# A change to a kernel

A Trainium2 kernel in Tile. Each change is traced through the code before it is run; then its result is given, and at the end why.

## The inputs

From the reference program:

~~~python
D_MODEL = 1024
BATCH = 1
SEQ = 512
DEPTH = 2
GRID_W = 64
CTX_LEN = 256
N_Q_HEADS = 8
N_KV_HEADS = 2
GQA_GROUP = N_Q_HEADS // N_KV_HEADS
HEAD_DIM = 128
ATTN_WIDTH = N_Q_HEADS * HEAD_DIM
KV_WIDTH = N_KV_HEADS * HEAD_DIM
ROPE_THETA = 10000.0
ROPE_FREQS = HEAD_DIM // 4
Q_BLOCK = 128
ATTN_SCALE = 1.0 / math.sqrt(HEAD_DIM)
GMLP_WIDTH = D_MODEL
GMLP_GROUPS = 4
GMLP_GROUP_DIM = GMLP_WIDTH // GMLP_GROUPS
CHUNK = 128
CONV_WIDTH = D_MODEL
CONV_KERNEL = 31
CONV_PAD = CONV_KERNEL // 2
N_BRANCHES = 3
D_FF = 4 * D_MODEL
EPS = 1e-6
Q_OFF = 0
K_OFF = Q_OFF + ATTN_WIDTH
V_OFF = K_OFF + KV_WIDTH
GU_OFF = V_OFF + KV_WIDTH
GV_OFF = GU_OFF + GMLP_WIDTH
CG_OFF = GV_OFF + GMLP_WIDTH
GATE_OFF = CG_OFF + 2 * CONV_WIDTH
IN_COLS = GATE_OFF + N_BRANCHES * D_MODEL
DEPTH_2 = 1
HEAD_DIM_2 = 64
GDN_HEADS = 6
GDN_CONV = 4
GDN_CHUNK = 64
GDN_WIDTH = GDN_HEADS * HEAD_DIM_2
NSA_HEADS = 6
NSA_KV_HEADS = 2
NSA_GROUP = NSA_HEADS // NSA_KV_HEADS
CMP_LEN = 32
WINDOW = 512
def setup_inputs(seed=0):
    out = dict(first_inputs(seed))
    for name, value in second_inputs(seed + 1).items():
        if name != "x":
            out[name + "_2"] = value
    return out
def setup_inputs(seed=0):
    import zlib
    import numpy as np
    out = dict(_drawn_inputs(seed))
    spreads = {}
    factors = {'ctx': 4.208,
     'q_norm_g': 8.0,
     'k_norm_g': 8.0,
     'conv_b': 7.147,
     'conv_norm_b': 8.0,
     'norm_mix_2': 5.479,
     'gdn_norm_2': 8.0,
     'nsa_q_norm_2': 8.0,
     'nsa_k_norm_2': 8.0,
     'cmp_pos_2': 6.276,
     'norm_ffn_2': 4.411}
    for name, (base, spread) in spreads.items():
        noise = np.random.default_rng([zlib.crc32(name.encode()), seed]).standard_normal(out[name].shape)
        drawn = base * np.exp(spread * noise) if base else spread * noise
        out[name] = __import__('jax').numpy.asarray(drawn.astype(out[name].dtype))
    for name, factor in factors.items():
        out[name] = (out[name] * factor).astype(out[name].dtype)
    return out
~~~

## The kernel

This version passes the check below. Parts that the changes do not touch are left out, as marked.

~~~python
import math
from contextlib import ExitStack
import numpy as np
import concourse.bass as bass
import concourse.tile as tile
from concourse import mybir
F32 = mybir.dt.float32
F32R = mybir.dt.float32r
AF = mybir.ActivationFunctionType
ALU = mybir.AluOpType
AX = mybir.AxisListType.X
PSUM = bass.MemoryType.PSUM
DRAM = bass.MemoryType.DRAM
P = 128
D = 1024
KT = 8
S = 512
NCTX = 256
EPS = 1e-6
CW = 256
Q0, K0, V0, GU0, GV0, CG0, CG1, GA0, GG0, GC0 = (
    0, 1024, 1280, 1536, 2560, 3584, 4608, 5632, 6656, 7680)
PC_MIXPRE, PC_MIXPOST, PC_FFPRE, PC_FFPOST, PC_CB, PC_CNG, PC_CNB, PC_GN = range(0, 64, 8)
PC_QN, PC_KN, PC_CONV, PC_ADAB = 64, 65, 66, 314
# ... lines 25 to 28 left out
K2_N = sum(math.prod(w) for _, w in K2)
class FM:
    def __init__(self, b, n, T, dt, name, new=None):
        self.b, self.n, self.T, self.dt, self.name = b, n, T, dt, name
# ... lines 33 to 43 left out
        self.fm, self.c0, self.c1, self.T = fm, c0, c1, c1 - c0
# ... lines 45 to 48 left out
        self.tiles, self.T = tiles, S
# ... lines 50 to 52 left out
NB = {"n": 5, "e": 2, "wr": 4, "wh": 4, "wl": 4, "gl": 3, "sm": 32, "t": 51}
class Parts:
    def __init__(self, b, n, T, dt, name, new=None):
        self.T = T
# ... lines 57 to 61 left out
        self.name, self.T, self.nt, self.ctx = name, T, T // P, ctx
        self.halves = HALVES if T == S else ((0, T),)
def advance(g, n=1):
    for _ in range(n):
# ... lines 66 to 73 left out
class Builder:
    def __init__(self, es, tc, I):
        self.tc, self.nc, self.I = tc, tc.nc, I
# ... lines 77 to 79 left out
        self.cp = ent(tc.tile_pool(name="cp", bufs=1))
        self.wp = ent(tc.tile_pool(name="wp", bufs=2))
        self.sp = ent(tc.tile_pool(name="sp", bufs=4))
        self.tp = ent(tc.tile_pool(name="tp", bufs=NB["t"]))
        self.dp = ent(tc.tile_pool(name="dp", bufs=1, space=DRAM))
# ... lines 85 to 88 left out
    def nm(self, name):
        self.uid += 1
        return f"{name}_{self.uid}"
    def fy(self, name, dt=F32):
        return self.xp.tile([P, S], dt, tag="fy", bufs=self.nfy, name=self.nm(name))
    def t(self, name, dt=F32):
        return self.tp.tile([P, S], dt, tag="t", name=self.nm(name))
    def n(self, name, T=S, dt=F32):
        return self.sp.tile([P, S], dt, tag="n", bufs=NB["n"], name=self.nm(name))[:, 0:T]
    def e(self, name, T=S, dt=F32):
        return self.sp.tile([P, S], dt, tag="e", bufs=NB["e"], name=self.nm(name))[:, 0:T]
    def psum(self, name="g"):
        return self.ps.tile([P, 512], F32, tag="g", bufs=4, name=self.nm(name))
    def psum2(self, name="s"):
        if self.ps_y:
            return self.ps.tile([P, 512], F32, tag="y", bufs=4, name=self.nm(name))
        return self.ps.tile([P, 1024], F32, tag="s2", bufs=2, name=self.nm(name))
    def small(self, n, name="sm"):
        return self.sp.tile([P, 24], F32, tag="sm", bufs=NB["sm"], name=self.nm(name))[:, 0:n]
# ... lines 108 to 122 left out
    def keeping(self, load, passes=2, num=KT):
        kept = {}
        def run(number):
            n = NB["wh"] if number < passes - 1 else 0
# ... lines 127 to 136 left out
    def wload(self, ap, n=KT * P):
        nc = self.nc
        raw = self.wp.tile([P, KT * P], F32, tag="wr", bufs=NB["wr"], name=self.nm("wr"))[:, 0:n]
        nc.sync.dma_start(raw, ap)
        hi = self.wp.tile([P, KT * P], F32R, tag="wh", bufs=NB["wh"], name=self.nm("wh"))[:, 0:n]
        lo = self.wp.tile([P, KT * P], F32R, tag="wl", bufs=NB["wl"], name=self.nm("wl"))[:, 0:n]
        nc.scalar.copy(hi, raw)
        self.wcount += 1
        eng = nc.gpsimd if self.pool_share and self.wcount % self.pool_share == 0 else nc.vector
        eng.tensor_tensor(lo, raw, hi.bitcast(F32), ALU.subtract)
        return hi, lo
    def wload_t(self, ap):
        nc, r = self.nc, []
        raw = self.wp.tile([P, KT * P], F32, tag="wr", bufs=NB["wr"], name=self.nm("wr"))
        nc.sync.dma_start(raw, ap)
        for u in range(2):
            hi, lo = self.t("wth", F32R), self.t("wtl", F32R)
            self.split(raw[:, u * S:(u + 1) * S], hi, lo)
# ... lines 155 to 161 left out
    def gemm(self, ps, W, act, n=P, ks=range(KT), first=0, last=KT - 1):
        for k in ks:
            w = W[k] if len(W) == KT else [w[:, k * n:(k + 1) * n] for w in W]
            self.mm3(ps, w, [x.k(k) for x in act], k == first, k == last)
# ... lines 166 to 177 left out
    def colsum(self, acc, T, ps=None):
# ... lines 179 to 182 left out
    def rsqrt(self, ss, n, scale, post=None, rows=P):
        nc = self.nc
        v = self.small(n)[0:rows]
        nc.vector.tensor_scalar(v, ss, scale, EPS, op0=ALU.mult, op1=ALU.add)
        r = self.small(n)[0:rows]
        nc.gpsimd.tensor_tensor(r, v, self.mhalf[0:rows].to_broadcast([rows, n]), ALU.pow)
        if post is not None:
            r2 = self.small(n)[0:rows]
            nc.vector.tensor_scalar(r2, r, post, None, op0=ALU.mult)
            return r2
        return r
    def bcast(self, col, T, ps=None):
# ... lines 195 to 199 left out
    def add_sq(self, acc, src, k, tile, eng=None):
# ... lines 201 to 203 left out
        else:
            sq = tile("sq", acc.shape[1])
            nc.scalar.activation(sq, src, AF.Square)
            (eng or nc.gpsimd).tensor_tensor(acc, acc, sq, ALU.add)
    def row_scale(self, acc, T):
        return self.rsqrt(self.colsum(acc, T), T // P, 1.0 / D)
    def norm_apply(self, x, T, bc, A, B, hi, lo, ks=range(KT)):
        nc = self.nc
        for k in ks:
# ... lines 213 to 215 left out
            if B is None:
                nc.scalar.activation(hi.k(k), u, AF.Copy, scale=A[:, k:k + 1])
                nc.gpsimd.tensor_scalar(f, u, A[:, k:k + 1], 1.0, op0=ALU.mult, op1=ALU.mult)
            else:
                nc.scalar.activation(hi.k(k), u, AF.Identity, scale=A[:, k:k + 1], bias=B[:, k:k + 1])
                nc.gpsimd.tensor_scalar(f, u, A[:, k:k + 1], B[:, k:k + 1], op0=ALU.mult, op1=ALU.add)
            nc.vector.tensor_tensor(lo.k(k), f, hi.k(k).bitcast(F32), ALU.subtract)
    def new_act(self, T, name, n=KT):
# ... lines 224 to 232 left out
        T = dram.shape[1] // KT
# ... lines 234 to 238 left out
    def store_half(self, x, dram, i):
        T = dram.shape[1] // KT
        dst = dram.rearrange("p (k t) -> p k t", t=T)
        for k, t in x.tiles.items():
            self.nc.sync.dma_start(dst[:, 2 * k:2 * k + 2, i * 256:i * 256 + 256],
# ... lines 244 to 248 left out
        nc, I = self.nc, self.I
        self.mhalf = self.cp.tile([P, 1], F32, name="mhalf")
        nc.vector.memset(self.mhalf, -0.5)
        self.ones = self.cp.tile([P, 1], F32, name="ones")
        nc.vector.memset(self.ones, 1.0)
        self.ident = self.cp.tile([P, P], F32, name="ident")
        nc.sync.dma_start(self.ident, I["ident"])
        self.c2 = self.cp.tile([P, 91], F32, name="c2")
        nc.sync.dma_start(self.c2, I["c2"])
        self.nm2 = self.c2[:, 75:91]
    def setup_layers(self, pool):
        nc, I = self.nc, self.I
        self.lp = pool
        self.cc = pool.tile([P, 2 * KT], F32, name="cc")
        nc.sync.dma_start(self.cc, I["cc"])
        sc = pool.tile([P, 2 * KT], F32, name="scc")
        nc.scalar.activation(sc, self.cc, AF.Silu)
        self.st = pool.tile([P, KT, 32], F32, name="adast")
        nc.vector.memset(self.st, 0.0)
        nc.vector.tensor_copy(self.st[:, :, 0:2], sc.rearrange("p (k v) -> p k v", v=2))
        self.pcol, self.mod, self.wsT, self.bsb = [], [], {}, {}
        for l in range(2):
            pc = pool.tile([P, PC_N], F32, name=f"pcol{l}")
            nc.sync.dma_start(pc, I["pcol"][l])
            self.pcol.append(pc)
            self.mod.append(pool.tile([P, 12, 2, 4], F32, name=f"mod{l}"))
    def setup_rope(self):
        nc, I, pool = self.nc, self.I, self.lp
        self.cos = pool.tile([P, S], F32, name="cos")
        self.sin = pool.tile([P, S], F32, name="sin")
        nc.sync.dma_start(self.cos, I["cos"])
        nc.sync.dma_start(self.sin, I["sin"])
    def setup_gmlp(self, l):
        nc, I, pool = self.nc, self.I, self.xp
        ws = pool.tile([P, 4, P], F32, tag="wsT", bufs=1, name=self.nm("wsT"))
        nc.sync.dma_start(ws, I["gmlp_wsT"][l])
        self.wsT[l] = ws
        bb = pool.tile([P, 4, P], F32, tag="bsb", bufs=1, name=self.nm("bsb"))
        nc.sync.dma_start(bb.rearrange("p a b -> p (a b)"),
                          I["gmlp_bs"][l].rearrange("a b -> (a b)").partition_broadcast(P))
        self.bsb[l] = bb
    def ada_jobs(self, l, c0, c1):
        nc = self.nc
        jobs = []
        v = {}
        def chunk(c, g):
# ... lines 295 to 301 stand in the diff
                    nc.tensor.matmul(v[c][r], self.st[:, 2 * g + u, :], raw[:, (2 * u + h) * CW:(2 * u + h + 1) * CW],
                                     start=(g == 0), stop=(g == 3))
        def row(c):
            r = self.lp.tile([P, CW], F32, tag="adarow", bufs=2, name=self.nm("adarow"))
            nc.vector.tensor_copy(r, v[c])
            v[c] = r
        def end(c):
            ps = self.psum("adat")[:, 0:CW]
            for b in range(2):
                nc.tensor.transpose(ps[:, b * P:(b + 1) * P], v[c][:, b * P:(b + 1) * P], self.ident)
            pv = ps.rearrange("p (b u h x) -> p h b u x", b=2, u=2, h=2)
            pc = self.pcol[l][:, PC_ADAB + 4 * c:PC_ADAB + 4 * c + 4]
            for x in range(2):
                dst = self.mod[l][:, c, x, :]
                for h in range(2):
                    nc.vector.tensor_reduce(dst[:, 2 * h:2 * h + 2], pv[:, h, :, :, x], AX, ALU.add)
                nc.vector.tensor_add(dst, dst, pc)
            del v[c]
        for c in range(c0, c1):
            for g in range(4):
                jobs.append(lambda c=c, g=g: chunk(c, g))
                if g == 1 and c > c0:
# ... lines 324 to 329 stand in the diff
        nc = self.nc
        r = self.lp.tile([P, KT], F32, tag=f"fold{s}_{i}", bufs=2, name=self.nm(name))
        g = self.pcol[l][:, pc:pc + KT].rearrange("p (a b) -> p a b", b=4)
        nc.vector.scalar_tensor_tensor(r.rearrange("p (a b) -> p a b", b=4), self.vec(l, i, s),
                                       1.0 if plus_one else 0.0, g, op0=ALU.add, op1=ALU.mult)
        return r
    def shift(self, l, s, i, name):
        r = self.lp.tile([P, KT], F32, tag=f"shift{s}_{i}", bufs=2, name=self.nm(name))
        self.nc.vector.tensor_copy(r.rearrange("p (a b) -> p a b", b=4), self.vec(l, i, s))
        return r
    def win(self, l, c0):
        return self.wload(self.I["w_in"][l, c0 // P, 0])
    def win_tok(self, l, c0):
        return self.wload_tok(self.I["w_in_t"][l, (c0 - GV0) // CW if c0 >= GV0 else 4])
    def rope(self, ps, T, t0, g):
        nc = self.nc
        a = self.n("ra", T)
        nc.scalar.activation(a, ps, AF.Copy, scale=g)
        r = self.n("rr", T)
        nc.scalar.activation(r[0:64], ps[64:128], AF.Copy, scale=g[64:128])
        nc.scalar.activation(r[64:128], ps[0:64], AF.Copy, scale=g[0:64])
        nc.vector.tensor_mul(a, a, self.cos[:, t0:t0 + T])
        nc.gpsimd.tensor_tensor(r, r, self.sin[:, t0:t0 + T], ALU.mult)
        nc.vector.tensor_add(a, a, r)
        return a
    def kv(self, st, l, h, c0, c1):
        nc, T = self.nc, c1 - c0
        hv = [Cols(x, c0, c1) for x in h]
        g = self.pcol[l][:, PC_KN:PC_KN + 1]
        K, V = self.new_act(T, "k" + st.name, 2), self.new_act(256, "v" + st.name, T // P)
        pend = []
        for m in range(2):
            ps = self.psum("k")[:, :T]
            self.gemm(ps, self.win(l, K0 + m * P), hv)
            sq = self.n("ksq", T)
            nc.scalar.activation(sq, ps, AF.Square)
            if st.ctx:
                a = self.n("ka", T)
                nc.scalar.activation(a, ps, AF.Copy, scale=g)
            else:
                a = self.rope(ps, T, c0, g)
            pend.append((a, sq))
            self.tick()
        W = self.win_tok(l, V0)
        for j in range(T // P):
# ... lines 375 to 377 left out
            if j == 0:
                ss = [self.colsum(sq, T) for _, sq in pend]
# ... lines 380 to 386 left out
    def attention(self, st, l, h, kvs, fill=()):
        nc, T, nqp = self.nc, st.T, st.nt // 2
        g = self.pcol[l][:, PC_QN:PC_QN + 1]
# ... lines 390 to 394 left out
        def project(hd, part):
            if part == 0:
# ... lines 397 to 415 left out
        def scores(hd, qp):
            q, rq = qs[hd]
            Ps = []
            for qt in (2 * qp, 2 * qp + 1):
# ... lines 420 to 423 left out
                mx = self.small(1)
                nc.vector.tensor_reduce(mx, s[:, :W], AX, ALU.max)
                nb = self.small(1)
                nc.vector.tensor_scalar(nb, mx, rq[:, qt:qt + 1], -1.0, op0=ALU.mult, op1=ALU.mult)
                p = self.xp.tile([P, 768], F32, tag="p", bufs=4, name=self.nm("p"))
                sm = self.small(1)
                nc.scalar.activation(p[:, :W], s[:, :W], AF.Exp, bias=nb, scale=rq[:, qt:qt + 1], accum_out=sm)
                rc = self.small(1)
                nc.vector.reciprocal(rc, sm)
                nc.gpsimd.tensor_scalar(p[:, :W], p[:, :W], rc, 1.0, op0=ALU.mult, op1=ALU.mult)
                Ps.append(p)
            work[hd, qp] = Ps
        def turn(hd, qp):
            Ps = work[hd, qp]
            PT = []
            for kp in range(nk // 2):
# ... lines 440 to 446 left out
                PT.append(pt)
# ... lines 448 to 461 left out
        for t in range(first, n + lv):
            if 0 <= t < n:
                scores(*units[t])
            hd, part = divmod(t + 2 * nqp, nqp)
            if nqp == 2:
                if 0 <= hd < 8:
                    project(hd, part)
                if part == 0 and 0 <= hd - 1 < 8:
# ... lines 470 to 488 left out
    def branch(self, st, l, h, act, wname, gate0, merged, ahead, out=None):
        nc, T = self.nc, st.T
# ... lines 491 to 499 left out
        for k in range(KT):
# ... lines 501 to 504 left out
            else:
                nc.vector.tensor_mul(sg.k(k), pb, sg.k(k))
                nc.gpsimd.tensor_tensor(merged.k(k), merged.k(k), sg.k(k), ALU.add)
# ... lines 508 to 512 left out
    def gmlp(self, st, l, h):
        nc, T = self.nc, st.T
        gv = [[self.t("gv") for _ in range(2)] for _ in range(st.nt)]
        ss = [self.small(4) for _ in range(st.nt)]
        for c in range(4):
            W = self.win_tok(l, GV0 + c * CW)
            for j in range(st.nt):
# ... lines 520 to 522 left out
                dst = gv[j][c // 2][:, o:o + CW]
                nc.scalar.activation(dst, ps, AF.Gelu_apprx_tanh)
                junk = self.e("junk", CW)
                nc.scalar.activation(junk, dst, AF.Square, accum_out=ss[j][:, c:c + 1])
                self.tick(0.5)
        for j in range(st.nt):
            s1 = self.small(1)
            nc.vector.tensor_reduce(s1, ss[j], AX, ALU.add)
            rs = self.rsqrt(s1, 1, 1.0 / D)
            for x in range(2):
                nc.gpsimd.tensor_scalar(gv[j][x], gv[j][x], rs, 1.0, op0=ALU.mult, op1=ALU.mult)
        act = self.new_act(T, "g")
        pend = None
        def finish(k, u):
# ... lines 537 to 542 left out
            nc.vector.scalar_tensor_tensor(v.rearrange("p (a b) -> p a b", b=P),
                                           sv.rearrange("p (a b) -> p a b", b=P),
                                           self.pcol[l][:, PC_GN + k:PC_GN + k + 1], bs,
                                           op0=ALU.mult, op1=ALU.add)
            nc.gpsimd.tensor_tensor(u, u, v, ALU.mult)
# ... lines 548 to 559 left out
    def conv_jobs(self, st, l, h, Y):
        nc, T = self.nc, st.T
        pc = self.pcol[l]
        jobs = []
        for k in range(KT):
            gls = []
            def proj(k=k, gls=gls):
                gl = self.xp.tile([P, S + 30], F32, tag="gl", bufs=NB["gl"], name=self.nm("gl"))
# ... lines 568 to 576 left out
                gls.append(gl)
            jobs.append(proj)
            for j in range(31):
                def tap(k=k, j=j, gls=gls):
                    w = pc[:, PC_CONV + j * KT + k:PC_CONV + j * KT + k + 1]
                    src = gls[0][:, j:j + T]
                    if j == 0:
                        nc.vector.tensor_scalar(Y.k(k), src, w, pc[:, PC_CB + k:PC_CB + k + 1],
                                                op0=ALU.mult, op1=ALU.add)
                    else:
                        nc.vector.scalar_tensor_tensor(Y.k(k), src, w, Y.k(k), op0=ALU.mult, op1=ALU.add)
                jobs.append(tap)
        order = [jobs[0], jobs[32]]
        for k in range(KT):
            order += jobs[32 * k + 1:32 * k + 32]
            if k + 2 < KT:
                order.append(jobs[32 * (k + 2)])
        return order
    def conv_act_jobs(self, st, l, Y, act):
        nc, T = self.nc, st.T
        pc = self.pcol[l]
# ... lines 598 to 604 left out
        def center():
            mu = self.small(st.nt)
            nc.vector.tensor_scalar(mu, self.colsum(v["ss"], T), 1.0 / D, None, op0=ALU.mult)
# ... lines 608 to 619 left out
        def apply(k):
            nc.vector.tensor_mul(Y.k(k), Y.k(k), v["bc"])
            nc.scalar.activation(Y.k(k), Y.k(k), AF.Silu, scale=pc[:, PC_CNG + k:PC_CNG + k + 1],
# ... lines 623 to 630 left out
    def acc(self, T, name="acc"):
        return self.sp.tile([P, 256], F32, tag="acc", bufs=4, name=self.nm(name))[:, 0:T]
# ... lines 633 to 639 left out
    def chain_jobs(self, y, T, acc, G, x, A, B, hv, done=None):
# ... lines 641 to 644 left out
        def b():
            bc = self.bcast(v["r"], T)
            v["acc"] = self.acc(T, "xacc")
            for k in range(KT):
                u = self.n("ru", T)
                nc.vector.tensor_mul(u, y.k(k), bc)
                nc.vector.scalar_tensor_tensor(x.k(k), u, G[:, k:k + 1], x.k(k), op0=ALU.mult, op1=ALU.add)
# ... lines 652 to 660 left out
    def spread(self, jobs, units):
        self.flush_bg()
        self.bg = list(jobs)
        self.bg_rate = len(self.bg) / units + 1e-6 if units else 1.0
    def mixer(self, st, l, h, kvs, early=(), jobs=lambda: ()):
        nc, T = self.nc, st.T
        with self.tc.tile_pool(name=f"mx{st.name}{l}", bufs=1) as self.xp:
# ... lines 668 to 689 left out
        def rest():
            self.spread(jobs(), 7.0 if st.ctx else None)
# ... lines 692 to 695 left out
    def ff(self, sts, hs, w1, w2, pre, tail, after, jobs=()):
# ... lines 697 to 707 left out
        def up(k, W, si, c0, c1):
# ... lines 709 to 715 left out
            for (hi, a, b), _ in parts:
                o = slice(a, b) if q < 3 else slice(0, 256)
                nc.scalar.activation(hi.k(k)[:, o], r[:, a - c0:b - c0], AF.Square)
            nc.gpsimd.tensor_tensor(r, r, r, ALU.mult)
            for (hi, a, b), (lo, _, _) in parts:
                o = slice(a, b) if q < 3 else slice(0, 256)
                nc.vector.tensor_tensor(lo.k(k)[:, o], r[:, a - c0:b - c0], hi.k(k)[:, o].bitcast(F32), ALU.subtract)
        def down(q, hid, k, W, si, c0, c1, acc=None, first=False):
# ... lines 724 to 728 left out
            else:
                self.gemm(ps, W, [seg(x) for x in hid[si]], ks=range(KT)[::-1], first=KT - 1, last=0)
# ... lines 731 to 741 left out
        for n, (c0, c1) in enumerate(HALVES):
# ... lines 743 to 748 left out
            if n == 0:
                self.spread(jobs, 45.0)
        def last(passes):
# ... lines 752 to 758 left out
        for q in range(4):
            for si in [list(range(len(sts)))] if q < 3 else [[s] for s in range(len(sts))][::-1]:
# ... lines 761 to 765 left out
                if q == 3 and si != [0]:
                    last([(si[0], 0, sts[si[0]].T)])
# ... lines 768 to 776 left out
        last([(0, *c) for c in HALVES])
# ... lines 778 to 780 left out
    def first_block(self):
        nc, I = self.nc, self.I
# ... lines 783 to 785 left out
        jobs = self.ada_jobs(0, 0, 4)
        for j in jobs[:-1]:
            j()
        ci = self.load_x(I["ctxT"], NCTX, "ci")
        rs = {}
        def stats(s, x, T):
            acc = self.n("acc", T)
            for k in range(KT):
                self.add_sq(acc, x.k(k), k, self.n, nc.vector)
            r = self.row_scale(acc, T)
            rs[s] = self.lp.tile([P, T // P], F32, name=f"rs{s}")
            nc.vector.tensor_copy(rs[s], r)
        stats(1, ci, NCTX)
        jobs[-1]()
        self.setup_rope()
        h, kvs = {}, []
        for l in range(2):
            last = l == 1
            A = [self.fold(l, s, 1, PC_MIXPRE, True, "A") for s in range(2)]
            B = [self.shift(l, s, 0, "B") for s in range(2)]
            if not last:
                h[1] = self.new_act(NCTX, "hc")
                self.norm_apply(ci, NCTX, self.bcast(rs[1], NCTX), A[1], B[1], *h[1])
                del ci
                kvc = self.kv(sc, l, h[1], 0, NCTX)
                self.pool_share = 2
                xs = {}
                def more():
                    xs["x"] = self.load_x(I["xT"], S, "xi")
                    return [lambda: stats(0, xs["x"], S)]
                mg = self.mixer(sc, l, h[1], [kvc], jobs=more)
                xi = xs.pop("x")
                self.pool_share = 0
                h[0] = self.new_act(S, "hx")
                self.spread(self.norm_jobs(xi, S, rs[0], A[0], B[0], h[0]), 7.0)
                y = FM(self, KT, NCTX, F32, "yc")
                self.run_bg()
                for k in range(KT):
                    ps = self.psum("woc")[:, :NCTX]
                    self.gemm(ps, self.wload(I["w_out"][l, k, 0]), mg)
                    nc.scalar.copy(y.k(k), ps)
                    self.tick()
                self.flush_bg()
                self.store_x(y, dram["yc"])
                del xi, y
                kvs = [self.kv(sx, l, h[0], *c) for c in HALVES] + [kvc]
            late = {}
            h2, sts = [], [sx]
            def context():
                late["G1"] = [self.fold(l, s, 2, PC_MIXPOST, False, "G1") for s in range(2)]
                late["A2"] = [self.fold(l, s, 4, PC_FFPRE, True, "A2") for s in range(2)]
                late["B2"] = [self.shift(l, s, 3, "B2") for s in range(2)]
                late["G2"] = [self.fold(l, s, 5, PC_FFPOST, False, "G2") for s in range(2)]
                if last:
                    return ()
                y, x = self.load_x(dram["yc"], NCTX, "yc"), self.load_x(I["ctxT"], NCTX, "xc")
                acc = self.acc(NCTX, "cacc")
                for k in range(KT):
                    self.add_sq(acc, y.k(k), k, self.n)
                h2.append(self.new_act(NCTX, "hc2"))
                sts.append(sc)
                return self.chain_jobs(y, NCTX, lambda: acc, late["G1"][1], x, late["A2"][1], late["B2"][1],
                                       h2[0], lambda: self.store_x(x, dram["c1"]))
            mg = self.mixer(sx, l, h[0], kvs, self.ada_jobs(0, 4, 12) if not last else (), context)
            G1, A2, B2, G2 = (late[n] for n in ("G1", "A2", "B2", "G2"))
            h2.insert(0, self.new_act(S, "hx2"))
            src, dst = (I["xT"] if l == 0 else dram["x2"]), dram[f"x{2 * l + 1}"]
            pre = []
            load = self.keeping(lambda k: self.wload(I["w_out"][l, k, 0]))
            for i, (c0, c1) in enumerate(HALVES):
                x, y = FM(self, KT, 256, F32, f"xm{i}"), FM(self, KT, 256, F32, f"yx{i}")
                self.load_half(x, src, i)
                acc = self.acc(256, "wacc")
                for n, (k, W) in enumerate(load(i)):
                    ps = self.psum("wo")[:, :256]
                    self.gemm(ps, W, [Cols(m, c0, c1) for m in mg])
                    nc.scalar.copy(y.k(k), ps)
                    self.add_sq(acc, y.k(k), n, self.e)
                    self.tick()
                pre = self.chain_jobs(y, 256, lambda acc=acc: acc, G1[0], x, A2[0], B2[0],
                                      [Cols(z, c0, c1) for z in h2[0]],
                                      lambda x=x, i=i: self.store_half(x, dst, i))
                if i == 0:
                    self.spread(pre, None)
            del x, y, mg
            h, kvs, xn = {}, {}, {}
            def tail(si, c0, c1, y, acc):
                T = c1 - c0
                s, i = sts[si].ctx, c0 // 256
                x = FM(self, KT, 256, F32, f"xn{s}{i}")
                if s:
                    self.load_half(x, dram["c1"], 0)
                else:
                    self.load_half(x, dram[f"x{2 * l + 1}"], i)
                if s not in h:
                    h[s] = self.new_act(sts[si].T, "hb" if last else "hn")
                hv = [Cols(z, c0, c1) for z in h[s]]
                if last:
                    return self.chain_jobs(y, T, acc, G2[s], x, self.nm2, None, hv,
                                           lambda: self.store_half(x, dram["x4"], i))
                An, Bn = self.fold(1, s, 1, PC_MIXPRE, True, "A"), self.shift(1, s, 0, "B")
                return self.chain_jobs(y, T, acc, G2[s], x, An, Bn, hv,
                                       None if s else lambda: self.store_half(x, dram["x2"], i))
            def after():
                if last:
                    self.project_pre(h[0])
                    return
                for key, st, c in (("c", sc, (0, NCTX)), (0, sx, HALVES[0]), (1, sx, HALVES[1])):
                    if key == 1:
                        self.flush_bg()
# ... lines 896 to 902 stand in the diff
        return h[0], dram["x4"]
    def setup2(self):
        nc, I, pool = self.nc, self.I, self.bp
        c = {}
        k2 = pool.tile([P, K2_N], F32, name="k2")
        nc.sync.dma_start(k2, I["k2"])
        o = 0
        for n, w in K2:
            v = k2[:, o:o + math.prod(w)]
            c[n] = v.rearrange("p (a b) -> p a b", a=w[0]) if len(w) == 2 else v
            o += math.prod(w)
        c["c2"] = self.c2
        self.c = c
        new = lambda n, w, k=4: pool.tile([P, k, w], F32, name=n)
        self.kq = [[pool.tile([P, 2, 256], F32, name=f"kq{p}{u}") for u in range(2)] for p in range(3)]
        self.us = new("us", 384)
        self.ksx = pool.tile([P, 32 + S], F32, name="ksx")
        self.vcm = pool.tile([P, P], F32, name="vcm")
        self.beta, self.gates, self.gc = new("beta", 6), new("gates", 18), new("gcs", 6)
        self.eg, self.ekd, self.glb = new("eg", 6), new("ekd", 6), new("glb", 3, 8)
        self.rq = new("rq", 6)
        self.ones2 = pool.tile([P, 2], F32, name="ones2")
        nc.vector.memset(self.ones2, 0.0)
        for x in range(2):
            nc.vector.memset(self.ones2[x * 64:x * 64 + 64, x:x + 1], 1.0)
        self.rqn = [pool.tile([P, 16], F32, name=f"rqn{t}") for t in range(3)]
        self.zs, self.qz, self.pm, self.X2 = {}, {}, [None] * 2, [None] * 2
        nel = pool.tile([P, 6], F32, name="nel")
        nc.scalar.activation(nel, c["a_log"], AF.Exp)
        nc.vector.tensor_scalar(nel, nel, -1.0, None, op0=ALU.mult)
        self.nel = nel
    def kqv(self, p, t0, n):
        return self.kq[p][t0 // 256][:, :, t0 % 256:t0 % 256 + n]
    def conv2(self, ps, i):
        nc = self.nc
        col = lambda j: self.c2[:, j * 9 + i:j * 9 + i + 1]
        y, raw = self.t("gy"), self.n("graw")
        nc.scalar.copy(raw, ps)
        nc.scalar.activation(y, ps, AF.Copy, scale=col(3))
        for d in range(1, 4):
            nc.vector.scalar_tensor_tensor(y[:, d:], raw[:, 0:S - d], col(3 - d), y[:, d:], op0=ALU.mult, op1=ALU.add)
        if i < 3:
            for u in range(2):
                nc.scalar.activation(self.kq[i][u][:, 1, :], y[:, u * 256:u * 256 + 256], AF.Silu)
        else:
            nc.scalar.activation(y, y, AF.Silu)
            self.kvf[i - 3] = y
    def cmp_in(self, ps, i):
        self.X2[i] = self.t("x2").rearrange("p (h m) -> p h m", h=2)
        for hd in range(2):
            for par in range(2):
                dst = self.X2[i][par * 64:par * 64 + 64, hd, :]
                src = ps[hd * 64:hd * 64 + 64].rearrange("p (m e) -> p e m", e=2)[:, par, :]
                if hd == 0:
                    self.nc.scalar.copy(dst, src)
                else:
                    self.nc.vector.tensor_copy(dst, src)
    def nsa_q(self, ps, t):
# ... lines 961 to 964 left out
        z = [self.t("qz") for _ in range(2)]
# ... lines 966 to 970 left out
    def nsa_q_stats(self, t):
# ... lines 972 to 977 left out
        nc.vector.tensor_scalar(self.rqn[t][:, 8:16], self.rqn[t][:, 0:8], -1.0, None, op0=ALU.mult)
    def pool_in(self, ps, i):
# ... lines 980 to 982 left out
        for sh, a in ((1, 0), (2, 0), (4, 0), (8, 64)) if i else ((1, 0), (2, 64)):
# ... lines 984 to 987 left out
            nc.gpsimd.tensor_tensor(nx[a:, sh:], cur[a:, sh:], cur[a:, 0:S - sh], ALU.add)
# ... lines 989 to 994 left out
    def z_in(self, ps, i):
        self.zs[i] = self.t("z")
        self.nc.scalar.activation(self.zs[i], ps, AF.Silu)
    def small_cols(self, tv):
        nc, c = self.nc, self.c
        new = lambda n: self.small(24, n).rearrange("p (j c) -> p j c", c=6)
# ... lines 1001 to 1006 left out
        nc.vector.tensor_scalar(e, x, -1.0, None, op0=ALU.mult)
        nc.vector.tensor_tensor(e, e, x, ALU.min)
        nc.scalar.activation(e, e, AF.Exp)
        nc.vector.tensor_scalar(u, e, 1.0, None, op0=ALU.add)
        nc.scalar.activation(l, u, AF.Ln)
        nc.vector.tensor_mul(l, l, e)
        nc.vector.tensor_scalar(u, u, -1.0, 2.0 ** -23, op0=ALU.add, op1=ALU.max)
        nc.vector.reciprocal(u, u)
        nc.vector.tensor_mul(l, l, u)
        nc.vector.scalar_tensor_tensor(g, x, 0.0, l, op0=ALU.max, op1=ALU.add)
# ... lines 1017 to 1025 left out
    def small_cols_last(self):
# ... lines 1027 to 1034 left out
        for par in range(2):
            src = ps3[:, 24 * (par + 1):24 * (par + 2)].rearrange("p (j q x) -> p j q x", q=3, x=2)
            dst = self.glb.rearrange("p (j e) q -> p j e q", e=2)
            for x in range(2):
                nc.scalar.activation(dst[x * 64:x * 64 + 64, :, par, :], src[x * 64:x * 64 + 64, :, :, x], AF.Exp)
    def project_pre(self, h):
        I = self.I
# ... lines 1042 to 1059 left out
    def project_first(self, h):
        I = self.I
# ... lines 1062 to 1071 left out
        nc, I = self.nc, self.I
# ... lines 1073 to 1095 left out
    def k_tok(self, h):
# ... lines 1097 to 1101 left out
        for j in range(4):
# ... lines 1103 to 1107 left out
            ss = self.small(4)
            nc.vector.tensor_reduce(ss, h64(sq), AX, ALU.add)
# ... lines 1110 to 1129 left out
    def compress(self, i):
# ... lines 1131 to 1134 left out
        xg = [self.t("xg")[:, 0:496].rearrange("p (e h n) -> p e h n", h=2, n=31) for _ in range(2)]
# ... lines 1136 to 1143 left out
        for u in range(2):
            for v in range(2):
                raw = self.wp.tile([P, KT * P], F32, tag="wr", bufs=NB["wr"], name=self.nm("cw1"))
                nc.sync.dma_start(raw, self.I["cmp_w1"][i, u, v])
                rv = raw.rearrange("p (k n) -> p k n", n=CW)
# ... lines 1149 to 1153 left out
        nc.scalar.activation(hid, ph, AF.Silu)
# ... lines 1155 to 1172 left out
        ss = self.small(2)[0:31]
        nc.vector.tensor_reduce(ss, h64(sq), AX, ALU.add)
# ... lines 1175 to 1181 left out
    def gdn_prep(self):
# ... lines 1183 to 1187 left out
        self.vt, self.kh, self.U, self.QK = ({} for _ in range(4))
        kz, dec, bs, eg = {}, {}, {}, {}
        def rows(p):
            tps = {}
            for what in "kqv":
# ... lines 1193 to 1203 left out
                ss = self.small(8)
                nc.vector.tensor_reduce(ss, h64(sq), AX, ALU.add)
# ... lines 1206 to 1212 left out
        def feats(p):
# ... lines 1214 to 1218 left out
            kz[p] = [self.t("kz") for _ in range(2)]
# ... lines 1220 to 1240 left out
            nc.gpsimd.tensor_tensor(jh(d), jh(d), two(self.beta, p), ALU.mult)
            nc.gpsimd.tensor_tensor(h64(bs[p]), h64(d), m8(c["strict"]), ALU.mult)
        def inner(p):
# ... lines 1244 to 1253 left out
            for u in range(2):
                kq = self.kq[p][u]
                nc.gpsimd.tensor_tensor(kq[:, 0, :], kq[:, 1, :], eg[p][:, u * 256:u * 256 + 256], ALU.mult)
# ... lines 1257 to 1268 left out
    def gdn_inverse(self):
# ... lines 1270 to 1275 left out
        def masked(g, lv, name, eng):
# ... lines 1277 to 1279 left out
            eng.tensor_tensor(e2(uo), u, m, ALU.mult)
# ... lines 1281 to 1288 left out
        def transpose(g):
            tp = self.psum("dt")
            for x in range(4):
                nc.tensor.transpose(tp[:, x * P:(x + 1) * P], E[g][:, x * P:(x + 1) * P], self.ident)
            Dm[g] = self.t("D")
            nc.scalar.copy(Dm[g], tp)
# ... lines 1295 to 1307 left out
        def solve(p):
            kg = self.t("kg")
            nc.gpsimd.tensor_tensor(jh(kg), jh(self.kh[p]), two(self.eg, p), ALU.mult)
            self.kd[p] = self.t("kd")
            nc.gpsimd.tensor_tensor(jh(self.kd[p]), jh(self.kh[p]), two(self.ekd, p), ALU.mult)
# ... lines 1313 to 1361 left out
    def gdn_scan(self):
# ... lines 1363 to 1367 left out
        vz = [self.t("vz")[:, 0:384] for _ in range(4)]
        for t in vz:
            nc.gpsimd.memset(t, 0.0)
        state = lambda: self.bp.tile([P, 384], F32, tag="S", bufs=3, name=self.nm("S"))
        St = state()
        nc.gpsimd.memset(St, 0.0)
        oT, late = {}, {}
        def out1(j, po):
# ... lines 1376 to 1379 left out
            ss = self.small(6)
            nc.vector.tensor_reduce(ss, h64(sq), AX, ALU.add)
            ro = self.rsqrt(ss, 6, 1.0 / 64)
            nc.vector.tensor_mul(h64(o), h64(o), bc(ro))
        for j in range(4):
            po = self.psum("o")
            for par in range(2):
# ... lines 1387 to 1389 left out
                if i < 7:
                    Sn = state()
                    nc.gpsimd.tensor_tensor(pp(Sn), pp(St), self.glb[:, i, :].unsqueeze(2).to_broadcast([P, 3, P]),
                                            ALU.mult)
# ... lines 1394 to 1418 left out
        for p in range(3):
# ... lines 1420 to 1423 left out
            nc.vector.scalar_tensor_tensor(z, tp, c["c2"][:, 40:41], z, op0=ALU.mult, op1=ALU.mult)
# ... lines 1425 to 1430 left out
    def nsa(self):
# ... lines 1432 to 1435 left out
        wide = lambda tag, n: self.wp.tile([P, KT * P], F32, tag=tag, bufs=NB[tag], name=self.nm(n))
        pr, pt, cmp3 = {}, {}, {}
        def scores(n, i):
# ... lines 1439 to 1445 left out
            if i == 0:
                pr[n] = [wide("wr", "psel"), wide("wr", "pwin"), self.t("pmid")]
# ... lines 1448 to 1468 left out
            if i == 0:
                todo.append((3, s[:, 288:320], self.rqn[t][:, 6 + x:7 + x], self.rqn[t][:, 14 + x:15 + x]))
# ... lines 1471 to 1473 left out
        def soft(sd, r, nr, gate):
            m = len(sd)
            mx, nb, sm, cf = (self.small(m) for _ in range(4))
            for b, (s, d) in enumerate(sd):
                nc.vector.tensor_reduce(mx[:, b:b + 1], s, AX, ALU.max)
            nc.vector.tensor_scalar(nb, mx, -1e25, nr, op0=ALU.max, op1=ALU.mult)
# ... lines 1480 to 1484 left out
            for b, (s, d) in enumerate(sd):
                nc.gpsimd.tensor_scalar(d, d, cf[:, b:b + 1], 1.0, op0=ALU.mult, op1=ALU.mult)
# ... lines 1487 to 1492 left out
        def turn(n, gs):
            x = n % 2
            if gs[0] == 0:
                pt[n] = [wide("wh" if x == 0 else "wl", "npt") for _ in range(3)]
            for gi in gs:
# ... lines 1498 to 1507 left out
                dst = pt[n][gi // 2][:, (gi % 2) * 512:(gi % 2) * 512 + 512]
                if gi % 2:
                    nc.scalar.copy(dst, tp)
                else:
                    nc.vector.tensor_copy(dst, tp)
# ... lines 1513 to 1569 left out
    def second_block(self, h, xin, out):
        nc, I = self.nc, self.I
# ... lines 1572 to 1574 left out
        with self.tc.tile_pool(name="bp", bufs=1) as self.bp:
# ... lines 1576 to 1584 left out
        for i, (c0, c1) in enumerate(HALVES):
# ... lines 1586 to 1588 left out
            for n, (k, W) in enumerate(load(i)):
                ps = self.psum("wo2")[:, :256]
                self.gemm(ps, W, [Cols(m, c0, c1) for m in y], ks=[3, 4, 5, 6, 7, 0, 1, 2], first=3, last=2)
# ... lines 1592 to 1614 left out
        with self.tc.tile_pool(name="ff2", bufs=1) as self.xp:
            self.ff([sx], [h2], lambda n: I["w_ff1_2"][n, 0], lambda n, q: I["w_ff2_2"][n, q], pre, tail,
                    lambda: None)
def build(tc, I, out):
    with ExitStack() as es:
        b = Builder(es, tc, I)
        b.setup()
        with tc.tile_pool(name="lp", bufs=1) as lp:
            b.ps_y = False
            with tc.tile_pool(name="ps", bufs=4, space=PSUM) as b.ps:
                b.setup_layers(lp)
                h, xd = b.first_block()
        b.ps_y = True
        with tc.tile_pool(name="ps2", bufs=4, space=PSUM) as b.ps:
            b.second_block(h, xd, out)
def _chunks(w):
    *lead, K, N = w.shape
    n = len(lead)
    w = w.reshape(*lead, K // D, KT, P, N // P, P)
    ax = list(range(n)) + [n + 3, n, n + 2, n + 1, n + 4]
    return np.ascontiguousarray(w.transpose(ax)).reshape(*lead, N // P, K // D, P, KT * P)
def _chunks_tok(w):
    *lead, K, N = w.shape
    n = len(lead)
    w = w.reshape(*lead, 2, 4, P, N // CW, CW)
    ax = list(range(n)) + [n + 3, n, n + 2, n + 1, n + 4]
    return np.ascontiguousarray(w.transpose(ax)).reshape(*lead, N // CW, 2, P, KT * P)
def _cols(v):
    v = np.asarray(v)
    return np.swapaxes(v.reshape(*v.shape[:-1], v.shape[-1] // P, P), -1, -2)
def _fm(x):
    T, N = x.shape
    return np.ascontiguousarray(x.T.reshape(N // P, P, T).transpose(1, 0, 2)).reshape(P, -1)
def _rope_tables():
    f = np.float32
    row = np.repeat(np.arange(S // 64), 64).astype(f)
    col = np.tile(np.arange(64), S // 64).astype(f)
    inv = (f(10000.0) ** (-np.arange(32, dtype=f) / f(32))).astype(f)
    ang = np.concatenate([row[:, None] * inv, col[:, None] * inv], axis=-1).astype(f)
    c, s = np.cos(ang).T.astype(f), np.sin(ang).T.astype(f)
    return np.concatenate([c, c], 0), np.concatenate([-s, s], 0)
def layout(i):
    i = {k: np.asarray(v) for k, v in i.items()}
    o = {}
# ... lines 1659 to 1665 stand in the diff
        o[n] = _chunks(i[n])
    L = 2
    o["pcol"] = np.concatenate(
        [_cols(i[n]) for n in ("mix_pre_g", "mix_post_g", "ffn_pre_g", "ffn_post_g", "conv_b", "conv_norm_g",
                               "conv_norm_b", "gmlp_norm_g")]
        + [i["q_norm_g"][:, :, None], i["k_norm_g"][:, :, None],
           _cols(i["conv_w"]).transpose(0, 2, 1, 3).reshape(L, P, 31 * KT), _cols(i["ada_b"])], -1)
    o["gmlp_wsT"] = i["gmlp_ws"].transpose(0, 3, 1, 2)
    o["gmlp_bs"] = i["gmlp_bs"]
    o["cos"], o["sin"] = _rope_tables()
    o["ident"] = np.eye(P, dtype=np.float32)
    f32 = np.float32
    w = i["w_in_2"][0]
    qkv, z, ba, q, kv, gate, u = np.split(w, [1152, 1536, 1548, 1932, 2700, 2718], axis=1)
    q = np.concatenate([q[:, h * 64:h * 64 + 64] for t in range(3) for h in (t, 3 + t)], 1)
    kc, vc, ks, vs, kw, vw = np.split(kv, 6, axis=1)
    big = np.concatenate([qkv, kc, vc, q, u, z], 1)
    o["w_in2"] = _chunks(big)[:, 0]
    wk = np.concatenate([ks, kw, ba, gate], 1).reshape(KT, P, CW + 30).transpose(1, 0, 2)
    o["w_in2k"] = np.zeros((3, P, 3, CW + 30), f32)
    for u in range(3):
        o["w_in2k"][u, :, :min(3, KT - 3 * u)] = wk[:, 3 * u:3 * u + 3]
    o["w_in2k"] = o["w_in2k"].reshape(3, P, -1)
    o["w_in2t"] = _chunks_tok(np.concatenate([vs, vw], 1))[0]
    dup = lambda v: np.concatenate([v, v], -1)[..., None]
    o["c2"] = np.concatenate(
        [_cols(i["conv_w_2"][0]).transpose(1, 0, 2).reshape(P, 36), dup(i["nsa_q_norm_2"][0]),
         dup(i["nsa_k_norm_2"][0, 1]), dup(i["nsa_k_norm_2"][0, 2]), dup(i["nsa_k_norm_2"][0, 0]),
         dup(i["gdn_norm_2"][0]), _cols(i["cmp_pos_2"][0, 0].reshape(-1)), _cols(i["cmp_pos_2"][0, 1].reshape(-1)),
         _cols(i["pool_scale_2"][0]), _cols(i["norm_mix_2"][0]), _cols(i["norm_ffn_2"][0])], 1)
    o["cmp_w1"] = i["cmp_w1_2"][0].reshape(2, 2, 2, 4, P, CW).transpose(0, 1, 2, 4, 3, 5).reshape(2, 2, 2, P, KT * P)
    pw = np.zeros((P, 2, P), f32)
    for g in range(4):
        a = (g % 2) * 64
        pw[a:a + 64, g // 2, a:a + 64] = i["pool_w_2"][0, g]
    wo = i["w_out_2"][0]
    rows = ([np.arange(384)] + [384 + h * 64 + np.arange(64) for t in range(3) for h in (t, 3 + t)]
            + [np.arange(768, 1024)])
    o["w_out2"] = _chunks(wo[np.concatenate(rows)])
    o["w_ff1_2"], o["w_ff2_2"] = _chunks(i["w_ffn1_2"][0]), _chunks(i["w_ffn2_2"][0])
    k = {}
    a = np.arange(P)
    same = (a[:, None] // 64) == (a[None] // 64)
    k["tri"] = (same & (a[:, None] <= a[None])).astype(f32)
    k["sellast"] = (same & (a[:, None] % 64 == 63)).astype(f32)
# ... lines 1711 to 1716 left out
    for b in (1, 2, 4, 8, 16, 32):
        lv.append((a[:, None] // (2 * b) == a[None] // (2 * b)) & (a[:, None] // b % 2 == 0) & (a[None] // b % 2 == 1))
    k["lvl"] = np.stack(lv, 1).astype(f32)
    k["trim"] = np.where(a[None] <= a[:, None], 0.0, -1e30).astype(f32)
    pos = np.arange(S).reshape(4, P)
# ... lines 1722 to 1724 left out
    k["cmpw2"] = i["cmp_w2_2"][0].reshape(2, 2, P, 64).transpose(2, 0, 1, 3)
    k["poolw"] = pw
    k["a_log"], k["dt_bias"] = (np.broadcast_to(i[n][0], (P, 6)) for n in ("a_log_2", "dt_bias_2"))
    o["k2"] = np.concatenate([k[n].reshape(P, -1) for n, _ in K2], 1)
# ... lines 1729 to 1733 left out
def kernel(**inputs):
# ... lines 1735 to 1746 left out
    return np.ascontiguousarray(got.reshape(P, KT, S).transpose(2, 1, 0)).reshape(1, S, D)
~~~

## The check

Each version is built for the chip and then run in the instruction-level simulator with its race detector on. The run must end, and the outputs must be finite and agree with the reference within bounds. A version can fail by a data race, a semaphore race, a deadlock, NaN or inf, wrong values, a read of memory that it has not written, or a refusal by the build. The simulator fills memory that was never written with NaN and refuses most reads of bytes that still belong to an earlier tile. Tile gives a tile its slot at its first write; tiles of one tag take their slots in the order in which the code first writes them, while other ready work may be reordered; a deadlock over slots is found when the kernel is built. The race detector takes semaphore waits and drains, with what follows from them, as order. Queue order serves between TensorE's matmuls and transposes, except in the row-tile case below; on another engine it does not order a compute instruction's write after an earlier compute instruction's read, whatever the distance. It also counts as data races, when nothing orders them, two engines on one PSUM bank and 32-partition quadrant, reads included; two matmuls from different row tiles of one tiling mode into one bank and quadrant; and two Pool instructions in which different Q7 cores both read or both write the same 16 partitions, the cores being counted from each operand's start partition. A wait on an engine's compute instruction covers its earlier compute instructions. Most reads of SBUF or PSUM bytes last written under another tensor's name are refused, padding included.

## Change 1, to the kernel above

~~~diff
--- before.py
+++ after.py
@@ -295,7 +295,7 @@
             if g == 0:
                 v[c] = self.psum("ada")[:, 0:CW]
             raw = self.wp.tile([P, KT * P], F32, tag="wr", bufs=NB["wr"], name=self.nm("wr"))
-            nc.sync.dma_start(raw, self.I["ada_w"][l, c, g])
+            nc.sync.dma_start(raw, self.I["ada_w"][c, g])
             for u in range(2):
                 for h in range(2):
                     r = slice(64 * u + 32 * h, 64 * u + 32 * h + 32)
@@ -324,6 +324,30 @@
                     jobs.append(lambda c=c: end(c - 1))
             jobs.append(lambda c=c: row(c))
         return jobs + [lambda: None, lambda: end(c1 - 1)]
+    def ada_dot_jobs(self, l):
+        nc = self.nc
+        row = []
+        def cond(x):
+            row[:] = [self.t("crow") for _ in range(2)]
+            for u in range(2):
+                nc.sync.dma_start(row[u], self.I["crow"][x, u].partition_broadcast(P))
+                nc.scalar.activation(row[u], row[u], AF.Silu)
+        def dot(x, c):
+            raw = self.wp.tile([P, KT * P], F32, tag="wr", bufs=NB["wr"], name=self.nm("wr"))
+            nc.sync.dma_start(raw, self.I["ada_wt"][c])
+            part = self.small(1)
+            acc = self.pcol[l][:, PC_ADAB + c:PC_ADAB + c + 1]
+            for u in range(2):
+                junk = self.e("junk")
+                dst = part if u == 0 else self.mod[l][:, c // 4, x, c % 4:c % 4 + 1]
+                nc.vector.tensor_tensor_reduce(junk, raw[:, u * S:(u + 1) * S], row[u], 1.0, acc,
+                                               ALU.mult, ALU.add, dst)
+                acc = part
+        jobs = []
+        for x, n in ((1, 16), (0, 48)):
+            jobs.append(lambda x=x: cond(x))
+            jobs += [lambda x=x, c=c: dot(x, c) for c in range(n)]
+        return jobs + [row.clear]
     def vec(self, l, i, s):
         return self.mod[l][:, 2 * i:2 * i + 2, s, :]
     def fold(self, l, s, i, pc, plus_one, name):
@@ -896,7 +920,7 @@
                     kvs[key] = self.kv(st, 1, h[st.ctx], *c)
             with self.tc.tile_pool(name=f"ff{l}", bufs=1) as self.xp:
                 self.ff(sts, h2, lambda n: I["w_ff1"][l, n, 0], lambda n, q: I["w_ff2"][l, n, q], pre, tail, after,
-                        self.ada_jobs(1, 0, 12) if not last else ())
+                        self.ada_dot_jobs(1) if not last else ())
             del h2
             if not last:
                 kvs = [kvs[0], kvs[1], kvs["c"]]
@@ -1659,7 +1683,9 @@
     o["xT"] = _fm(i["x"][0])
     o["ctxT"] = _fm(i["ctx"][0])
     o["cc"] = np.stack([_cols(i["c"][0]), _cols(i["c_ctx"])], -1).reshape(P, 2 * KT)
-    o["ada_w"] = i["ada_w"].reshape(2, 4, 2, P, 12, 512).transpose(0, 4, 1, 3, 2, 5).reshape(2, 12, 4, P, KT * P)
+    o["ada_w"] = i["ada_w"][0].reshape(4, 2, P, 12, 512).transpose(3, 0, 2, 1, 4).reshape(12, 4, P, KT * P)
+    o["ada_wt"] = i["ada_w"][1].T.reshape(48, P, D)
+    o["crow"] = np.stack([i["c"][0], i["c_ctx"]]).reshape(2, 2, S)
     w = i["w_in"]
     o["w_in_t"] = _chunks_tok(np.concatenate([w[..., GV0:CG0], w[..., V0:GU0]], -1))
     for n in ("w_in", "w_attn_o", "w_gmlp_o", "w_conv_o", "w_out", "w_ff1", "w_ff2"):
~~~

### Trace

1. The diff, hunk by hunk.
 - Hunk 1 drops the layer index from the `ada_w` load, which becomes `[c, g]`. Tag `wr`, `[128, 1024]`.
 - Hunk 2 adds `ada_dot_jobs`. It takes two tiles of tag `t` for `crow`, one `wr` tile per dot, `small(1)` (tag `sm`, 32 slots), `e("junk")` (2 slots), and single columns of `self.mod[l]`.
 - Hunk 3 swaps the jobs of the layer-0 `ff` call from `ada_jobs(1, 0, 12)` to `ada_dot_jobs(1)`.
 - Hunk 4 changes the host layout: `ada_w` holds layer 0 only, and `ada_wt` and `crow` are new.

2. Hunk 1 with hunk 4. Does `[c, g]` find the same block? The old array had axes (L,4,2,P,12,512), transposed by (0,4,1,3,2,5). Without L the array is (4,2,P,12,512), and (3,0,2,1,4) gives (12,4,P,2,512). That is the same order, reshaped to `(12, 4, P, KT * P)`. The remaining printed callers are `self.ada_jobs(0, 0, 4)` and `self.ada_jobs(0, 4, 12)`, both layer 0. This closes.

3. Layout of `ada_wt`. `i["ada_w"][1].T` is (6144, 1024), and the reshape gives `[c][p][d]` with output column 128c+p. For c=0, 17 and 47 the output columns start at 0, 2176 and 6016. The bias is `PC_ADAB + c`, taken from `_cols(i["ada_b"])`, whose column c holds elements 128c+p, so it matches. The destination is `mod[:, c // 4, x, c % 4]`; for c=47 that is [11, x, 3], the last column of `[P, 12, 2, 4]`. `vec` reads `2 * i:2 * i + 2`, that is c from 8i to 8i+7, so placement agrees with the old `mod[l][:, c, x, :]`.

4. Layout of `crow`. `np.stack([c[0], c_ctx])` puts c at x=0 and c_ctx at x=1, the order in which `cc` stacks them. The reshape gives two halves of 512. `row[u]` meets `raw[:, u * S:(u + 1) * S]`, both covering d from 512u to 512u+511. `partition_broadcast(P)` on a 512-vector fills a `[128, 512]` tile. The DMA writes all of it before the in-place Silu, with Tile supplying the wait.

5. The dot itself. For u=0, `acc` is the bias column and `dst` is `part`; then `acc = part`, and for u=1 the start value is `part` and the result goes to the mod column. The sum is bias + first half + second half, as intended provided the scalar seeds the reduction; the definition of `tensor_tensor_reduce` is not printed and the Trainium skill does not describe that builder. `part` is written and then read as a pointer scalar by the next VectorE instruction. The VectorE page warns that such a read is stale without a semaphore; Tile tracks both accesses and sets the wait. All operands are fp32 in SBUF and start at partition 0, so the two-quadrant hazard does not arise.

6. Slots. The first trip takes one `wr`, one `sm` and two `e` tiles, all dead at the end of the job; nothing is held from one dot to the next except `row`. At the second `cond`, the new tiles replace the old ones, whose last readers (`dot(1, 15)`) are already written in the code, so a write waiting for their release has no cycle by itself. The two extra `t` tiles live through much of `ff`; what else holds the 51 slots there is in left-out lines, so the count cannot be formed.

7. Order against the readers. There are 1+16+1+48+1 = 67 jobs over 45 units. The tail of layer 0 uses `fold(1, s, 1, ...)` and `shift(1, s, 0, ...)` for s=1 and s=0. The x=1 dots come first. Whether all jobs run before the tail is traced depends on left-out lines of `ff`; `spread` itself begins with `self.flush_bg()`, so the next spread would run what remains.

8. Coverage of `mod[1]`: which columns are written? The loop is `for x, n in ((1, 16), (0, 48))`. For x=0, c runs 0 to 47, so all 12 blocks are written. For x=1, c runs 0 to 15, giving c//4 of 0, 1, 2 and 3 only. So `mod[1][:, 0:4, 1, :]` is written and `mod[1][:, 4:12, 1, :]` is not. The tile is made in `setup_layers` with no memset, and the removed `ada_jobs(1, 0, 12)` was what wrote both x for every block: `for x in range(2): dst = self.mod[l][:, c, x, :]`.

9. Is anything in blocks 4 to 11 read for s=1? At l=1 the loop top reads i=1 and i=0 for both s: blocks 2:4 and 0:2, written. Then the mixer is given `context`, whose first lines run before the `if last: return ()`:
 `late["G1"] = [self.fold(l, s, 2, PC_MIXPOST, False, "G1") for s in range(2)]`.
 With l=1, s=1, i=2, `vec` gives `mod[1][:, 4:6, 1, :]`, never written. A2 (i=4) reads 8:10, B2 (i=3) reads 6:8 through `tensor_copy`, and G2 (i=5) reads 10:12, all at s=1 and all unwritten.

10. Could `context` be skipped at l=1? The code after the mixer unpacks `G1, A2, B2, G2 = (late[n] for n in ("G1", "A2", "B2", "G2"))`, which would raise KeyError if it were not called. So it runs, and `fold` issues its `scalar_tensor_tensor` unconditionally for s=1. The results `G1[1]`, `A2[1]`, `B2[1]` and `G2[1]` are not used at l=1, because `sts` is `[sx]` and the tail's s is 0. The output values would therefore stay right, yet the read is still issued.

11. Could the bytes hold something anyway? `mod1` is a tile of `lp` with `bufs=1` and its own name, allocated at setup and alive through `first_block`; the pools printed before it stay open beside it. No earlier tile's write passes into these columns under this name. They hold the simulator's NaN fill, and the first instruction to touch them is VectorE's fold for G1, s=1.

12. Weighing. Layout, indices and the dot chain close; the slots of `t` stay open for lack of lines, as does the builder's signature of `tensor_tensor_reduce`. The certain fault is the read of `mod[1][:, 4:6, 1, :]` in the layer-1 `context`, on every schedule. It is a read of never-written memory; the NaN it would carry goes only into unused columns, so a report as NaN on the way ranks second. The forecast is a refusal at that read.

Verdict before the run: it reads memory that it has not written, or goes out of bounds (chance of passing: 6 in 100).

### Result

The version read memory that it had not written, or went out of bounds.

~~~text
RuntimeError: Attempt to read data for sbuf tensor mod1_95 (id: 16) accessed memory that's uninitialized
~~~

## Trying a fix

Step 9 found this fault. The tensor `mod1_95` is `self.mod[1]`, whose columns `[:, 4:12, 1, :]` no dot writes; the message gives no columns. The layer-1 folds and shift for `s` = 1 are unused, so `context` should not issue them.

~~~diff
--- before.py
+++ after.py
@@ -857,8 +857,9 @@
             h2, sts = [], [sx]
             def context():
-                late["G1"] = [self.fold(l, s, 2, PC_MIXPOST, False, "G1") for s in range(2)]
-                late["A2"] = [self.fold(l, s, 4, PC_FFPRE, True, "A2") for s in range(2)]
-                late["B2"] = [self.shift(l, s, 3, "B2") for s in range(2)]
-                late["G2"] = [self.fold(l, s, 5, PC_FFPOST, False, "G2") for s in range(2)]
+                ns = 1 if last else 2
+                late["G1"] = [self.fold(l, s, 2, PC_MIXPOST, False, "G1") for s in range(ns)]
+                late["A2"] = [self.fold(l, s, 4, PC_FFPRE, True, "A2") for s in range(ns)]
+                late["B2"] = [self.shift(l, s, 3, "B2") for s in range(ns)]
+                late["G2"] = [self.fold(l, s, 5, PC_FFPOST, False, "G2") for s in range(ns)]
                 if last:
                     return ()
~~~

At layer 1 only `s` = 0 is folded, and its 48 columns are all written; the two folds at the loop top read blocks 0 to 3, written for both. Index 1 of the four lists is used only at layer 0. No tile is added. What remains open is what the first stop may have hidden: the seeding of `tensor_tensor_reduce`, and whether the 67 jobs end before the layer-0 tail reads their columns. Chance of passing: 85 in 100.

The patched version passed the check.

The pass confirms that, in the simulator, no read of unwritten memory remains and the outputs stay within bounds; the patched version was not run on a chip. The patch cures the fault and gives up nothing of the change. Two wordings in the forecast are wrong, though its blocks are right. Of "the two folds at the loop top" only `A` is a fold, which reads blocks 2 and 3; `B` is a shift, which reads blocks 0 and 1. "At layer 1 only `s` = 0 is folded" holds for `context` alone, since the loop top still issues `A` and `B` for both `s`.

## Why change 1 failed

The rule that decides the case is that a VectorE read of never-written SBUF is refused, even where its result goes unused. It comes from the check's text. Before the change these columns were protected by `ada_jobs(1, 0, 12)`, which wrote both x of all 12 blocks. On a chip the stale columns would feed only results that the printed layer-1 code leaves unused, so by the code only the checker objects (not run).

The trace in hindsight. Steps 8 and 9 decided it, and their recount agrees. Step 11 has `mod1` allocated at setup, but Tile gives a tile its slot at its first write, here by a dot; that write does not cover the dropped columns, so the finding stands.

Step 5 left open whether the scalar of `tensor_tensor_reduce` seeds the sum, step 6 the 51 slots of tag `t`, and step 7 whether all jobs run before the tail; steps 6 and 7 rested on left-out lines. The patched version keeps all of these lines, so its pass settles the seeding for the simulator, to within the bounds on the outputs, and shows that the slots suffice and that the columns which the tail reads are written before it; it does not by itself show that all jobs run before the tail. The NaN ranked second in step 12 has the same source, and the patched version does not have it.

To carry over. When a change writes fewer columns of a tile that is never memset, list every read of the dropped columns, including reads whose results go unused, such as a fold issued ahead of an early return.
